# Two-layer trunk of FFN, mLSTM, gated MLP, embedding gate and layer norms

A Trainium2 kernel in Tile, and a series of changes to it. Each change is traced through the code, then its result is given.

The kernel carries 512 tokens of width 1024 through two layers, with the residual in `xt` and its transpose held as two F32R parts, `xh` and `xl`. `Weights` streams the large weights in a fixed order: SP loads one of three raw tiles, ACT copies the high part, and DVE or GpSimd subtracts to get the low part, into six `main` slots or four `rows` slots. PE forms most products as three matmuls in PSUM, with four `ps_up` and four `ps_dn` banks, and ACT and DVE drain them. Tile orders the engines through the accesses to each tile, and the body stands under `tc.manual_schedule()`, so each engine's instructions keep the order of the code. The counts in `free`, the list `held` and the queue `hooks` decide where in that order the next weight tiles and the next turned blocks of `xt` are written.

## The inputs

The reference program's inputs, by name, type and shape:

~~~text
x: float32 [1, 512, 1024]
p: float32 [2, 1, 512, 256]
ln_g: float32 [2, 4, 1024]
ln_b: float32 [2, 4, 1024]
ffn1_wgu: float32 [2, 1024, 5632]
ffn1_wd: float32 [2, 2816, 1024]
ffn2_wgu: float32 [2, 1024, 5632]
ffn2_wd: float32 [2, 2816, 1024]
ml_w_in: float32 [1, 1024, 6152]
ml_b_in: float32 [1, 6152]
ml_conv: float32 [1, 4, 2048]
ml_norm_g: float32 [1, 2048]
ml_w_out: float32 [1, 2048, 1024]
gm_w_in: float32 [1, 1024, 4096]
gm_b_in: float32 [1, 4096]
gm_vn_g: float32 [1, 2048]
gm_vn_b: float32 [1, 2048]
gm_ws: float32 [1, 8, 128, 128]
gm_bs: float32 [1, 8, 128]
gm_w_out: float32 [1, 2048, 1024]
ple_wp: float32 [2, 256, 1024]
ple_wg: float32 [2, 1024, 1024]
ple_bg: float32 [2, 1024]
~~~

## The kernel

This version passes the check below.

~~~python
from collections import deque
from contextlib import ExitStack
import concourse.bass as bass
import concourse.tile as tile
from concourse import mybir
from concourse.masks import make_identity
from concourse._compat import with_exitstack
F32 = mybir.dt.float32
F32R = mybir.dt.float32r
AF = mybir.ActivationFunctionType
OP = mybir.AluOpType
PSUM = bass.MemoryType.PSUM
DRAM = bass.MemoryType.DRAM
P = 128
D = 1024
KB = D // P
SEQ = 512
TB = SEQ // P
DEPTH = 2
HID = 2816
HB = HID // P
HEADS = 4
DQK = 256
DV = 512
QK = HEADS * DQK
INNER = HEADS * DV
HV = DV // 2
CONV = 4
GW = 2 * D
GRP = 8
PLE = 256
ALPHA = (2.0 * DEPTH) ** 0.25
EPS = 1e-5
NEG = -1e30
RAW_BUFS = 3
W_BUFS = 6
class Weights:
    def __init__(self, nc, raw_pool, split_pool):
        self.nc, self.raw_pool = nc, raw_pool
        self.pools = {"main": split_pool, "rows": None}
        self.loads, self.order = [], []
        self.left, self.raws = [], []
        self.next_split = 0
        self.ready = deque()
        self.free = {"main": W_BUFS, "rows": 0, "none": 0}
        self.held = []
    def add(self, *loads, kind="main"):
        first = len(self.loads)
        self.loads.extend(ap for ap, _ in loads)
        self.left.extend(len(views) for _, views in loads)
        for i in range(len(loads[0][1])):
            self.order.extend((first + j, views[i], kind) for j, (_, views) in enumerate(loads))
    def load(self):
        j = len(self.raws)
        if j >= len(self.loads) or (j >= RAW_BUFS and self.left[j - RAW_BUFS]):
            return False
        ap = self.loads[j]
        _, a, b = ap.shape
        raw = self.raw_pool.tile([P, 2048], F32, name="wraw", tag="wraw")
        raw = raw[:, :a * b].rearrange("p (a b) -> p a b", a=a)
        self.nc.sync.dma_start(raw, ap)
        self.raws.append(raw)
        return True
    def fill(self, most=1000, low=None):
        while most and self.next_split < len(self.order):
            j, view, kind = self.order[self.next_split]
            if not self.free[kind]:
                return
            while len(self.raws) <= j:
                self.load()
            raw = self.raws[j][view]
            shape = list(raw.shape)
            hi = self.pools[kind].tile(shape, F32R, name="whi", tag="whi")
            lo = self.pools[kind].tile(shape, F32R, name="wlo", tag="wlo")
            self.nc.scalar.activation(hi, raw, AF.Copy)
            (low or self.nc.vector).tensor_sub(lo, raw, hi.bitcast(F32))
            self.ready.append((hi, lo))
            self.free[kind] -= 1
            self.next_split += 1
            self.left[j] -= 1
            most -= 1
            while self.load():
                pass
    def take(self):
        while not self.ready:
            self.refill()
        return self.ready.popleft()
    def release(self, n=1, kind="main", later=False, low=None):
        if later:
            self.held.extend([kind] * n)
        else:
            self.free[kind] += n
            self.fill(low=low)
    def refill(self, n=1):
        for kind in self.held[:n]:
            self.free[kind] += 1
        del self.held[:n]
        self.fill()
    def open_rows(self, pool, n):
        self.pools["rows"], self.free["rows"] = pool, n
@with_exitstack
def hybrid_trunk(ctx: ExitStack, tc, x, p, ln_g, ln_b, ffn1_wgu, ffn1_wd, ffn2_wgu, ffn2_wd,
                 ml_w_in, ml_b_in, ml_conv, ml_norm_g, ml_w_out,
                 gm_w_in, gm_b_in, gm_vn_g, gm_vn_b, gm_ws, gm_bs, gm_w_out,
                 ple_wp, ple_wg, ple_bg, out):
    nc = tc.nc
    ctx.enter_context(tc.manual_schedule())
    const = ctx.enter_context(tc.tile_pool(name="const", bufs=1))
    raw_pool = ctx.enter_context(tc.tile_pool(name="raw", bufs=RAW_BUFS))
    split_pool = ctx.enter_context(tc.tile_pool(name="split", bufs=W_BUFS))
    act = ctx.enter_context(tc.tile_pool(name="act", bufs=1))
    tmp = ctx.enter_context(tc.tile_pool(name="tmp", bufs=4))
    small = ctx.enter_context(tc.tile_pool(name="small", bufs=4))
    ps_up = ctx.enter_context(tc.tile_pool(name="ps_up", bufs=4, space=PSUM))
    ps_dn = ctx.enter_context(tc.tile_pool(name="ps_dn", bufs=4, space=PSUM))
    dram = ctx.enter_context(tc.tile_pool(name="dram", bufs=1, space=DRAM))
    mm = nc.tensor.matmul
    vec, sca, pool = nc.vector, nc.scalar, nc.gpsimd
    def mm3(ps, st, mv, start, stop):
        mm(ps, st[0], mv[0], start=start, stop=False)
        mm(ps, st[0], mv[1], start=False, stop=False)
        mm(ps, st[1], mv[0], start=False, stop=stop)
    def split(hi, lo, src):
        sca.activation(hi, src, AF.Copy)
        vec.tensor_sub(lo, src, hi.bitcast(F32))
    def up_bank(name):
        return ps_up.tile([P, 512], F32, name=name, tag="up")
    def dn_bank(name):
        return ps_dn.tile([P, 512], F32, name=name, tag="dn")
    def tmp_tile(name):
        return tmp.tile([P, 512], F32, name=name, tag="tmp")
    def row_ap(src, offset, n):
        return bass.AP(tensor=src.tensor, offset=src.offset + offset, ap=[[0, P], [1, n]])
    W = Weights(nc, raw_pool, split_pool)
    cols2 = [(slice(None), slice(None), slice(0, P)), (slice(None), slice(None), slice(P, 2 * P))]
    rows2 = [(slice(None), slice(0, 1)), (slice(None), slice(1, 2))]
    half4 = [(slice(None), slice(0, 2)), (slice(None), slice(2, 4))]
    def kp(w):
        return w.rearrange("(kb p) c -> p kb c", p=P)
    def w_cols(w, c0):
        return kp(w)[:, :, c0:c0 + 2 * P]
    def add_pairs(w, a0, b0):
        W.add((w_cols(w, a0), cols2), (w_cols(w, b0), cols2))
    def add_rows(w, kb, n, kind="main"):
        for k in range(kb, kb + n, 2):
            W.add((kp(w)[:, k:k + 2, :], rows2), kind=kind)
    def add_wide(w, c0, kind="main"):
        for k in (0, 4):
            W.add((kp(w)[:, k:k + 4, c0:c0 + 512], half4), kind=kind)
    FFN_CHUNKS = [2, 4, 4, 4, 4, 4]
    def ffn_weights(wgu, wd):
        at = 0
        for c, n in enumerate(FFN_CHUNKS):
            for b in range(n):
                if at in (0, HB - 1):
                    for c0 in (at * P, HID + at * P):
                        W.add((kp(wgu)[:, :, c0:c0 + P], [slice(None)]))
                elif at % 2:
                    add_pairs(wgu, at * P, HID + at * P)
                at += 1
                if b == 0 and c:
                    add_rows(wd, at - 1 - FFN_CHUNKS[c - 1], FFN_CHUNKS[c - 1], "rows")
        add_rows(wd, at - FFN_CHUNKS[-1], FFN_CHUNKS[-1], "rows")
    def ml_weights():
        win, wout = ml_w_in[0], ml_w_out[0]
        def o_w(h):
            add_rows(wout, 4 * h, 4)
        for h in range(HEADS):
            W.add((w_cols(win, h * DQK), cols2))
            W.add((w_cols(win, QK + h * DQK), cols2))
            add_wide(win, 2 * QK + h * DV)
            z0 = 2 * QK + INNER + h * DV
            W.add((w_cols(win, z0), cols2))
            W.add((w_cols(win, z0 + 2 * P), cols2))
            if h:
                o_w(h - 1)
        o_w(HEADS - 1)
    def gm_weights():
        win, wout = gm_w_in[0], gm_w_out[0]
        for c in range(4):
            add_wide(win, GW + c * 512)
        for b in range(16):
            if b in (0, 15):
                W.add((kp(win)[:, :, b * P:(b + 1) * P], [slice(None)]))
            elif b % 2:
                W.add((w_cols(win, b * P), cols2))
            if b and b % 4 == 0:
                add_rows(wout, b - 4, 4)
        add_rows(wout, 12, 4)
    def ple_weights(i):
        add_rows(ple_wp[i], 0, 2)
        add_wide(ple_wg[i], 0)
        add_wide(ple_wg[i], 512, "rows")
    ffn_weights(ffn1_wgu[0], ffn1_wd[0])
    ml_weights()
    ffn_weights(ffn2_wgu[0], ffn2_wd[0])
    ple_weights(0)
    ffn_weights(ffn1_wgu[1], ffn1_wd[1])
    gm_weights()
    ffn_weights(ffn2_wgu[1], ffn2_wd[1])
    ple_weights(1)
    xt = act.tile([P, TB, D], F32, name="xt")
    xh = act.tile([P, KB, SEQ], F32R, name="xh")
    xl = act.tile([P, KB, SEQ], F32R, name="xl")
    for t in range(TB):
        nc.sync.dma_start(xt[:, t], x[0, t * P:(t + 1) * P, :])
        if t:
            W.load()
    ident = const.tile([P, P], F32, name="ident")
    make_identity(nc, ident)
    eps_pow = const.tile([P, 1], F32, name="eps_pow")
    vec.memset(eps_pow, -0.5)
    def xs(kb, t0, t1):
        return xh[:, kb, t0:t1], xl[:, kb, t0:t1]
    def turn_x(t, bank=dn_bank):
        for g in range(2):
            ps = bank("xps").rearrange("p (k c) -> p k c", k=4)
            for k in range(4):
                kb = 4 * g + k
                nc.tensor.transpose(ps[:, k], xt[:, t, kb * P:(kb + 1) * P], ident)
            dst = (slice(None), slice(4 * g, 4 * g + 4), slice(t * P, (t + 1) * P))
            sca.activation(xh[dst], ps, AF.Copy)
            vec.tensor_sub(xl[dst], ps, xh[dst].bitcast(F32))
    NCOL = 160
    cols = const.tile([P, NCOL], F32, name="cols")
    col_at = {}
    def load_columns():
        srcs = [("conv", ml_conv[0].rearrange("j (a c) -> (j a) c", c=P)),
                ("b_qk", ml_b_in[0, :2 * QK].rearrange("(a c) -> a c", c=P)),
                ("b_z", ml_b_in[0, 2 * QK + INNER:2 * QK + 2 * INNER].rearrange("(a c) -> a c", c=P)),
                ("norm_g", ml_norm_g[0].rearrange("(a c) -> a c", c=P)),
                ("b_u", gm_b_in[0, :GW].rearrange("(a c) -> a c", c=P)),
                ("vn_g", gm_vn_g[0].rearrange("(a c) -> a c", c=P)),
                ("vn_b", gm_vn_b[0].rearrange("(a c) -> a c", c=P))]
        at, tiles = 0, []
        for name, ap in srcs:
            col_at[name] = at
            n = ap.shape[0]
            done = 0
            while done < n:
                t, r = divmod(at, P)
                if t == len(tiles):
                    tiles.append(tmp.tile([P, P], F32, name=f"prow{t}", tag="pad", bufs=3))
                m = min(n - done, P - r)
                sca.dma_start(tiles[t][r:r + m], ap[done:done + m])
                done += m
                at += m
        assert at == NCOL
        def turn():
            ps = dn_bank("colps")
            for t, rows in enumerate(tiles):
                m = min(P, NCOL - t * P)
                nc.tensor.transpose(ps[:, t * P:t * P + m], rows[:m], ident[:m, :m])
            vec.tensor_copy(cols, ps[:, :NCOL])
        return turn
    gwh = const.tile([P, KB, 8], F32R, name="gwh")
    gwl = const.tile([P, KB, 8], F32R, name="gwl")
    gbias = const.tile([2 * HEADS, 1], F32, name="gbias")
    tri = const.tile([P, P], F32, name="tri")
    ones_r = const.tile([P, P], F32R, name="ones_r")
    all_ones = ones_r.bitcast(F32)
    def load_gates():
        o = 2 * QK + 2 * INNER
        graw = small.tile([P, KB, 8], F32, name="graw", bufs=1)
        sca.dma_start(graw, kp(ml_w_in[0])[:, :, o:])
        sca.dma_start(gbias, ml_b_in[0, o:].rearrange("(a c) -> a c", c=1))
        def finish():
            vec.tensor_copy(gwh, graw)
            vec.tensor_sub(gwl, graw, gwh.bitcast(F32))
        vec.memset(all_ones, 1.0)
        pool.affine_select(out=tri, in_=all_ones, pattern=[[1, P]], compare_op=OP.is_ge, fill=0.0, base=0,
                           channel_multiplier=-1)
        return finish
    def col(name, i):
        c = col_at[name] + i
        return cols[:, c:c + 1]
    class Norm:
        def __init__(self, layer, k, out=None):
            self.out = out
            self.g_bc = act.tile([P, D], F32, name="g_bc", tag="g_bc")
            self.b_bc = act.tile([P, D], F32, name="b_bc", tag="b_bc")
            o = (layer * 4 + k) * D
            sca.dma_start(self.g_bc, row_ap(ln_g, o, D))
            sca.dma_start(self.b_bc, row_ap(ln_b, o, D))
        def stats(self, t, i, n):
            if i == 0:
                self.st = small.tile([P, n, 6], F32, name="st", tag=f"st{n}")
            vec.bn_stats(self.st[:, i], xt[:, t, i * D // n:(i + 1) * D // n])
        def apply(self, t, shared=False):
            y = xt[:, t]
            mv = small.tile([P, 2], F32, name="mv", tag="mv")
            vec.bn_aggr(mv, self.st)
            rs = small.tile([P, 2], F32, name="rs", tag="rs")
            vec.tensor_scalar(rs[:, 0:1], mv[:, 1:2], EPS, None, op0=OP.add)
            pool.tensor_tensor(rs[:, 1:2], rs[:, 0:1], eps_pow, op=OP.pow)
            mean, rstd = mv[:, 0:1], rs[:, 1:2]
            for h in range(2):
                c = slice(h * 512, (h + 1) * 512)
                if shared and h:
                    pool.tensor_scalar(y[:, c], y[:, c], mean, rstd, op0=OP.subtract, op1=OP.mult)
                    pool.tensor_mul(y[:, c], y[:, c], self.g_bc[:, c])
                    pool.tensor_add(y[:, c], y[:, c], self.b_bc[:, c])
                else:
                    vec.scalar_tensor_tensor(y[:, c], y[:, c], mean, self.g_bc[:, c], op0=OP.subtract, op1=OP.mult)
                    vec.scalar_tensor_tensor(y[:, c], y[:, c], rstd, self.b_bc[:, c], op0=OP.mult, op1=OP.add)
                if self.out is not None:
                    nc.sync.dma_start(self.out[0, t * P:(t + 1) * P, c], y[:, c])
    def residual(t, half, ps, first):
        dst = xt[:, t, half * 512:(half + 1) * 512]
        if first:
            vec.scalar_tensor_tensor(dst, dst, ALPHA, ps, op0=OP.mult, op1=OP.add)
        else:
            vec.tensor_add(dst, dst, ps)
    hooks = []
    def run_hook():
        if hooks:
            hooks.pop(0)()
    def set_hooks():
        hooks.extend([lambda: turn_x(TB - 2), lambda: turn_x(TB - 1), lambda: W.refill(3)])
    def down(hs, first, norm=None, kind="main"):
        n = len(hs)
        ws = []
        for t in range(TB):
            banks = [dn_bank("dps"), dn_bank("dps")]
            for k in range(n):
                if k == len(ws):
                    ws.append(W.take())
                if norm is not None and t >= 2 and k == 1:
                    turn_x(t - 2, up_bank)
                st = [a[:, t * P:(t + 1) * P] for a in hs[k]]
                for half, ps in enumerate(banks):
                    mv = [a[:, 0, half * 512:(half + 1) * 512] for a in ws[k]]
                    mm3(ps, st, mv, k == 0, k == n - 1)
                if t == TB - 1:
                    if norm is None:
                        W.release(1, kind)
                    elif kind == "main":
                        W.release(later=k > 0, low=pool)
            for half, ps in enumerate(banks):
                residual(t, half, ps, first)
                if norm is not None:
                    norm.stats(t, half, 2)
            if norm is not None:
                norm.apply(t, t < TB - 1)
        if norm is not None:
            set_hooks()
    def up(ps, w, t0=0, t1=SEQ):
        for kb in range(KB):
            mm3(ps[:, t0:t1], [a[:, kb] for a in w], xs(kb, t0, t1), kb == 0, kb == KB - 1)
    def up_staged(n):
        banks = [up_bank("sup") for _ in range(n)]
        ws = []
        for ps in banks:
            ws.append(W.take())
            up(ps, ws[-1], 0, 256)
            if len(ws) < n:
                run_hook()
        for ps, w in zip(banks, ws):
            up(ps, w, 256, SEQ)
        return banks
    def up_tokens(t, ws, ps, c=slice(0, 512), hook=None, release=None):
        for kb in range(KB):
            if kb // 2 == len(ws):
                ws.append(W.take())
            if kb == 2 and hook is not None:
                hook()
            mm3(ps, xs(kb, t * P, (t + 1) * P), [a[:, kb % 2, c] for a in ws[kb // 2]], kb == 0, kb == KB - 1)
            if t == TB - 1 and kb % 2:
                (release or W.release)()
    def new_h(pool):
        return (pool.tile([P, SEQ], F32R, name="hh", tag="hh"), pool.tile([P, SEQ], F32R, name="hl", tag="hl"))
    def ffn(layer, k, prepare=None):
        with tc.tile_pool(name="hpool", bufs=5) as hpool, tc.tile_pool(name="rows", bufs=4) as rows:
            W.open_rows(rows, 4)
            if prepare is not None:
                prepare(hpool)
            banks = deque(up_staged(3))
            staged = len(banks)
            def project():
                if banks:
                    return banks.popleft()
                ps = up_bank("fps")
                up(ps, W.take())
                return ps
            pending = None
            for c, n in enumerate(FFN_CHUNKS):
                hs = []
                for b in range(n):
                    sg, hf = tmp_tile("sg"), tmp_tile("hf")
                    pg = project()
                    sca.activation(sg, pg, AF.Silu)
                    W.release()
                    pu = project()
                    vec.scalar_tensor_tensor(hf, sg, 0.5, pu, op0=OP.mult, op1=OP.mult)
                    h = new_h(hpool)
                    split(h[0], h[1], hf)
                    hs.append(h)
                    W.release()
                    run_hook()
                    if b == 0 and pending is not None:
                        down(pending, c == 1, kind="rows")
                pending = hs
            down(pending, False, Norm(layer, k), kind="rows")
            W.open_rows(None, 0)
    def mlstm():
        b_in = ml_b_in
        with tc.tile_pool(name="ml", bufs=1) as mp:
            rows_d = dram.tile([HEADS, SEQ], F32, name="rows_d")
            reach = mp.tile([P, 4, TB, HEADS], F32, name="reach")
            floor = mp.tile([P, TB, HEADS], F32, name="floor")
            gt = mp.tile([P, 9, TB, HEADS], F32, name="gt")
            ig, lf, bc = (gt[:, i] for i in (0, 1, 2))
            gr = {}
            def flat(a):
                return a.rearrange("p a b -> p (a b)")
            def gate_products():
                ps = up_bank("gps")
                for kb in range(KB):
                    mm3(ps[:2 * HEADS], (gwh[:, kb], gwl[:, kb]), xs(kb, 0, SEQ), kb == 0, kb == KB - 1)
                g = tmp.tile([2 * HEADS, SEQ], F32, name="grow", tag="pad", bufs=3)
                sca.activation(g, ps[:2 * HEADS], AF.Identity, bias=gbias)
                gr["g"] = g
            def gate_logs():
                ps = up_bank("gcol")[:, :TB * 2 * HEADS].rearrange("p (t c) -> p t c", t=TB)
                for t in range(TB):
                    nc.tensor.transpose(ps[:, t], gr["g"][:, t * P:(t + 1) * P], ident[:2 * HEADS, :2 * HEADS])
                fg, e, z, z2, q = (gt[:, i] for i in range(4, 9))
                vec.tensor_copy(ig, ps[:, :, 0:HEADS])
                vec.tensor_copy(fg, ps[:, :, HEADS:])
                vec.scalar_tensor_tensor(e, fg, -1.0, fg, op0=OP.mult, op1=OP.max)
                sca.activation(e, e, AF.Exp, scale=-1.0)
                vec.tensor_scalar(z, e, 2.0, None, op0=OP.add)
                vec.reciprocal(z, z)
                vec.tensor_mul(z, z, e)
                vec.tensor_mul(z2, z, z)
                n = 8
                vec.tensor_scalar(q, z2, 1.0 / (2 * n + 1), None, op0=OP.mult)
                for i in range(n - 1, 0, -1):
                    vec.scalar_tensor_tensor(q, q, 1.0 / (2 * i + 1), z2, op0=OP.add, op1=OP.mult)
                vec.scalar_tensor_tensor(q, q, 1.0, z, op0=OP.add, op1=OP.mult)
                vec.tensor_scalar(fg, fg, 0.0, None, op0=OP.min)
                vec.scalar_tensor_tensor(lf, q, -2.0, fg, op0=OP.mult, op1=OP.add)
            def gate_sums():
                ps = dn_bank("gsum")
                n = TB * HEADS
                mm(ps[:, :n], tri, flat(lf), start=True, stop=True)
                mm(ps[:, n:2 * n], all_ones, flat(lf), start=True, stop=True)
                rows = [up_bank("irow"), up_bank("frow")]
                for src, dst in zip((ig, lf), rows):
                    for j in range(TB):
                        nc.tensor.transpose(dst[:HEADS, j * P:(j + 1) * P], src[:, j], ident)
                tot = gt[:, 3]
                vec.tensor_copy(flat(bc), ps[:, :n])
                vec.tensor_copy(flat(tot), ps[:, n:2 * n])
                m = tmp.tile([HEADS, SEQ], F32, name="mrow", tag="pad", bufs=3)
                irow = tmp.tile([HEADS, SEQ], F32, name="irow_s", tag="pad", bufs=3)
                sca.activation(irow, rows[0][:HEADS], AF.Copy)
                vec.tensor_tensor_scan(m, rows[1][:HEADS], irow, 0.0, op0=OP.add, op1=OP.max)
                gr["m"] = m
                vec.tensor_sub(reach[:, 0], ig, bc)
                vec.tensor_add(reach[:, 1], reach[:, 0], tot)
                vec.tensor_add(reach[:, 2, 0:2], reach[:, 1, 0:2], tot[:, 1:3])
                vec.tensor_add(reach[:, 3, 0:1], reach[:, 2, 0:1], tot[:, 2:3])
            def gate_rows():
                brow, mcol = up_bank("brow"), dn_bank("mcol")
                m = gr["m"]
                for j in range(TB):
                    nc.tensor.transpose(brow[:HEADS, j * P:(j + 1) * P], bc[:, j], ident)
                for j in range(TB):
                    nc.tensor.transpose(mcol[:, j * HEADS:(j + 1) * HEADS], m[:, j * P:(j + 1) * P],
                                        ident[:HEADS, :HEADS])
                r = tmp.tile([HEADS, SEQ], F32, name="rrow", tag="pad", bufs=3)
                vec.tensor_sub(r, brow[:HEADS], m)
                nc.gpsimd.dma_start(rows_d, r)
                sca.activation(flat(floor), mcol[:, :TB * HEADS], AF.Exp, scale=-1.0)
            def big(tag, dt, name):
                return mp.tile([P, 4, SEQ], dt, name=name, tag=tag)
            def project_qk(h, between=()):
                qh, ql = big("A", F32R, "qh"), big("B", F32R, "ql")
                banks = deque(up_staged(3) if hooks else ())
                for i in range(4):
                    if banks:
                        ps = banks.popleft()
                    else:
                        ps = up_bank("qps")
                        up(ps, W.take())
                    ch = (i // 2 * QK + h * DQK) // P + i % 2
                    pad = tmp.tile([P, SEQ + 4], F32, name="pad", tag="pad", bufs=3)
                    vec.memset(pad[:, 0:3], 0.0)
                    sca.activation(pad[:, 3:3 + SEQ], ps, AF.Identity, bias=col("b_qk", ch))
                    acc = tmp_tile("acc")
                    vec.tensor_scalar(acc, pad[:, 0:SEQ], col("conv", ch), None, op0=OP.mult)
                    for j in range(1, CONV):
                        vec.scalar_tensor_tensor(acc, pad[:, j:j + SEQ], col("conv", j * 16 + ch), acc,
                                                 op0=OP.mult, op1=OP.add)
                    sca.activation(acc, acc, AF.Silu)
                    split(qh[:, i], ql[:, i], acc)
                    W.release()
                    run_hook()
                    if i % 2 and i // 2 < len(between):
                        between[i // 2]()
                return qh, ql
            def project_v(h, between=()):
                ws = []
                vb = tmp.tile([P, DV], F32, name="vb", tag="tmp")
                sca.dma_start(vb, row_ap(b_in, 2 * QK + h * DV, DV))
                vh = mp.tile([P, TB, DV + 2], F32R, name="vh", tag="vh")
                vl = mp.tile([P, TB, DV], F32R, name="vl", tag="vl")
                vec.memset(vh[:, :, HV:HV + 2].bitcast(F32), 1.0)
                for t in range(TB):
                    ps = dn_bank("vps")
                    up_tokens(t, ws, ps)
                    vf = tmp_tile("vf")
                    vec.tensor_add(vf, ps, vb)
                    split(vh[:, t, :HV], vl[:, t, :HV], vf[:, :HV])
                    split(vh[:, t, HV + 2:], vl[:, t, HV:], vf[:, HV:])
                    if t < len(between) and between[t]:
                        between[t]()
                return vh, vl
            def project_z(h, sz, i):
                ps = up_bank("zps")
                up(ps, W.take())
                sca.activation(sz[:, i], ps, AF.Sigmoid, bias=col("b_z", h * 4 + i))
                vec.tensor_scalar(sz[:, i], sz[:, i], col("norm_g", h * 4 + i), None, op0=OP.mult)
                W.release()
            def load_row(h):
                rt = mp.tile([P, SEQ], F32, name="rbc", tag="rbc")
                nc.gpsimd.dma_start(rt, bass.AP(tensor=rows_d.tensor, offset=rows_d.offset + h * SEQ,
                                                ap=[[0, P], [1, SEQ]]))
                return rt
            def scores(h, qk, rt):
                qh, ql = qk
                res = []
                for j in range(TB):
                    n = SEQ - j * P
                    ps = (dn_bank if j % 2 else up_bank)("sps")
                    s = slice(j * P, (j + 1) * P)
                    for e in range(2):
                        mm3(ps[:, :n], (qh[:, 2 + e, s], ql[:, 2 + e, s]),
                            (qh[:, e, j * P:], ql[:, e, j * P:]), e == 0, e == 1)
                    ex = tmp.tile([P, n], F32, name="ex", tag="pad", bufs=3)
                    pool.affine_select(out=ex[:, :P], in_=rt[:, s], pattern=[[1, P]], compare_op=OP.is_ge,
                                       fill=NEG, base=0, channel_multiplier=-1)
                    for d in range(TB - j):
                        src = ex[:, :P] if d == 0 else rt[:, (j + d) * P:(j + d + 1) * P]
                        sca.activation(ex[:, d * P:(d + 1) * P], src, AF.Exp, bias=reach[:, d, j, h:h + 1])
                    sf = tmp_tile("sf")
                    vec.scalar_tensor_tensor(sf[:, :n], ps[:, :n], DQK ** -0.5, ex, op0=OP.mult, op1=OP.mult)
                    sh = mp.tile([P, n], F32R, name="sh", tag=f"sh{j}")
                    sl = mp.tile([P, n], F32R, name="sl", tag=f"sl{j}")
                    split(sh, sl, sf[:, :n])
                    res.append((sh, sl))
                return res
            def mix(h, ss, v):
                vh, vl = v
                hn = big("A", F32, "hn")
                for t in reversed(range(TB)):
                    bank = up_bank if t >= 2 else dn_bank
                    pa, pb = bank("nps"), bank("nps")
                    for j in range(t + 1):
                        s = slice((t - j) * P, (t - j + 1) * P)
                        sh, sl = ss[j]
                        first, last = j == 0, j == t
                        mm(pa[:, :HV + 2], sh[:, s], vh[:, j, :HV + 2], start=first, stop=False)
                        mm(pa[:, :HV], sh[:, s], vl[:, j, :HV], start=False, stop=False)
                        mm(pa[:, :HV + 2], sl[:, s], vh[:, j, :HV + 2], start=False, stop=last)
                        mm(pb[:, :HV], sh[:, s], vh[:, j, HV + 2:], start=first, stop=False)
                        mm(pb[:, :HV], sh[:, s], vl[:, j, HV:], start=False, stop=False)
                        mm(pb[:, :HV], sl[:, s], vh[:, j, HV + 2:], start=False, stop=last)
                    r = small.tile([P, 6], F32, name="hr", tag="hr")
                    den = pa[:, HV:HV + 1]
                    st = small.tile([P, 2, 6], F32, name="hst", tag="st")
                    vec.bn_stats(st[:, 0], pa[:, :HV])
                    vec.tensor_scalar(r[:, 0:1], den, -1.0, floor[:, t, h:h + 1], op0=OP.mult, op1=OP.max)
                    vec.tensor_max(r[:, 0:1], r[:, 0:1], den)
                    vec.bn_stats(st[:, 1], pb[:, :HV])
                    vec.reciprocal(r[:, 1:2], r[:, 0:1])
                    vec.tensor_mul(r[:, 2:3], r[:, 1:2], r[:, 1:2])
                    mv = small.tile([P, 2], F32, name="hmv", tag="mv")
                    vec.bn_aggr(mv, st)
                    vec.tensor_scalar(r[:, 3:4], mv[:, 1:2], r[:, 2:3], EPS, op0=OP.mult, op1=OP.add)
                    pool.tensor_tensor(r[:, 4:5], r[:, 3:4], eps_pow, op=OP.pow)
                    vec.tensor_mul(r[:, 5:6], r[:, 4:5], r[:, 1:2])
                    for e, ps in enumerate((pa, pb)):
                        vec.tensor_scalar(hn[:, t, e * HV:(e + 1) * HV], ps[:, :HV], mv[:, 0:1], r[:, 5:6],
                                          op0=OP.subtract, op1=OP.mult)
                return hn
            def gate_turn(h, hn, sz):
                hh, hl = big("hh", F32R, "hh"), big("hl", F32R, "hl")
                for t in range(TB):
                    ps = (dn_bank if t % 2 else up_bank)("hps").rearrange("p (k c) -> p k c", k=4)
                    for i in range(4):
                        nc.tensor.transpose(ps[:, i], hn[:, t, i * P:(i + 1) * P], ident)
                    s = slice(t * P, (t + 1) * P)
                    hf = tmp_tile("hzf").rearrange("p (k c) -> p k c", k=4)
                    vec.tensor_mul(hf, ps, sz[:, :, s])
                    split(hh[:, :, s], hl[:, :, s], hf)
                return [(hh[:, i], hl[:, i]) for i in range(4)]
            prev = None
            for h in range(HEADS):
                if h == 0:
                    qk = project_qk(h, (gate_products,))
                    v = project_v(h, (gate_logs, None, gate_sums, gate_rows))
                    rt = load_row(h)
                else:
                    rt = load_row(h)
                    qk = project_qk(h)
                    v = project_v(h)
                ss = scores(h, qk, rt)
                sz = big("B", F32, "sz")
                for i in range(2):
                    project_z(h, sz, i)
                hn = mix(h, ss, v)
                for i in range(2, 4):
                    project_z(h, sz, i)
                if prev is not None:
                    down(prev, h == 1)
                prev = gate_turn(h, hn, sz)
            down(prev, False, Norm(0, 1))
    def gmlp():
        with tc.tile_pool(name="gm", bufs=1) as mp, tc.tile_pool(name="ghpool", bufs=4) as hpool:
            vf = mp.tile([P, TB, GW], F32, name="gvf")
            wsh = mp.tile([P, GRP, P], F32R, name="wsh")
            wsl = mp.tile([P, GRP, P], F32R, name="wsl")
            wsts = [hpool.tile([P, 4, P], F32, name="wst", tag="hh") for _ in range(2)]
            for a in range(2):
                sca.dma_start(wsts[a], gm_ws[0, 4 * a:4 * a + 4].rearrange("g t s -> t g s"))
            def spatial_weights():
                rsum = act.tile([P, GRP, P], F32, name="rsum", tag="g_bc")
                bsb = act.tile([P, GRP, P], F32, name="bsb", tag="b_bc")
                sca.dma_start(bsb.rearrange("p g c -> p (g c)"), row_ap(gm_bs, 0, GRP * P))
                for a in range(2):
                    wst = wsts[a]
                    ps = up_bank("wsps").rearrange("p (k c) -> p k c", k=4)
                    for k in range(4):
                        nc.tensor.transpose(ps[:, k], wst[:, k], ident)
                    s = slice(4 * a, 4 * a + 4)
                    sca.activation(wsh[:, s], ps, AF.Copy)
                    vec.tensor_sub(wsl[:, s], ps, wsh[:, s].bitcast(F32))
                vec.memset(wsh[64:128, :, 0:64].bitcast(F32), 0.0)
                vec.memset(wsl[64:128, :, 0:64].bitcast(F32), 0.0)
                return rsum, bsb
            def spatial_sums(rsum):
                for a in range(2):
                    s = slice(4 * a, 4 * a + 4)
                    ps = up_bank("rsps")
                    mm(ps, ones_r, wsh[:, s].rearrange("p g c -> p (g c)"), start=True, stop=False)
                    mm(ps, ones_r, wsl[:, s].rearrange("p g c -> p (g c)"), start=False, stop=True)
                    vec.tensor_copy(rsum[:, s].rearrange("p g c -> p (g c)"), ps)
            st = mp.tile([P, TB, 4, 6], F32, name="gst")
            for c in range(4):
                ws = []
                vb = tmp.tile([P, 512], F32, name="gvb", tag="tmp")
                sca.dma_start(vb, row_ap(gm_b_in, GW + c * 512, 512))
                for t in range(TB):
                    if t:
                        run_hook()
                    ps = dn_bank("gvps")
                    up_tokens(t, ws, ps)
                    dst = vf[:, t, c * 512:(c + 1) * 512]
                    vec.tensor_add(dst, ps, vb)
                    sca.activation(dst, dst, AF.Gelu)
                    vec.bn_stats(st[:, t, c], dst)
                    if c == 3:
                        mv = small.tile([P, 2], F32, name="gmv", tag="mv")
                        vec.bn_aggr(mv, st[:, t])
                        rs = small.tile([P, 2], F32, name="grs", tag="rs")
                        vec.tensor_scalar(rs[:, 0:1], mv[:, 1:2], EPS, None, op0=OP.add)
                        pool.tensor_tensor(rs[:, 1:2], rs[:, 0:1], eps_pow, op=OP.pow)
                        vec.tensor_scalar(vf[:, t], vf[:, t], mv[:, 0:1], rs[:, 1:2], op0=OP.subtract, op1=OP.mult)
                if c == 1:
                    rsum, bsb = spatial_weights()
                if c == 2:
                    spatial_sums(rsum)
            def gate_u(b):
                ps = up_bank("gups")
                up(ps, W.take())
                uf = tmp.tile([P, SEQ], F32, name="guf", tag="pad", bufs=3)
                sca.activation(uf, ps, AF.Gelu, bias=col("b_u", b))
                return uf
            def split_v(b):
                if b % 2:
                    vh, vl = (tmp.tile([P, TB, P], F32R, name="gv", tag="tmp") for _ in range(2))
                else:
                    vh = mp.tile([P, TB, P], F32R, name="gvh", tag="gvh")
                    vl = mp.tile([P, TB, P], F32R, name="gvl", tag="gvl")
                split(vh, vl, vf[:, :, b * P:(b + 1) * P])
                return vh, vl
            def spatial(b, uf, v):
                vh, vl = v
                g = b // 2
                ps = up_bank("sps")
                for t in range(TB):
                    mm3(ps[:, t * P:(t + 1) * P], (vh[:, t], vl[:, t]), (wsh[:, g], wsl[:, g]), True, True)
                add = mp.tile([P, P], F32, name="gadd", tag="gadd", bufs=2)
                vec.scalar_tensor_tensor(add, rsum[:, g], col("vn_b", b), bsb[:, g], op0=OP.mult, op1=OP.add)
                hf = tmp_tile("ghf")
                vec.scalar_tensor_tensor(hf.rearrange("p (t c) -> p t c", t=TB), ps.rearrange("p (t c) -> p t c", t=TB),
                                         col("vn_g", b), add[:, None, :].to_broadcast([P, TB, P]),
                                         op0=OP.mult, op1=OP.add)
                vec.tensor_mul(hf, hf, uf)
                h = new_h(hpool)
                split(h[0], h[1], hf)
                return h
            vs = deque([split_v(0), split_v(1)])
            us = deque([gate_u(0)])
            W.release()
            hs = []
            for b in range(16):
                last = b % 4 == 3
                if not last:
                    us.append(gate_u(b + 1))
                hs.append(spatial(b, us.popleft(), vs.popleft()))
                if b + 2 < 16:
                    vs.append(split_v(b + 2))
                if not last:
                    W.release()
                else:
                    if b + 1 < 16:
                        us.append(gate_u(b + 1))
                        W.release()
                    down(hs, b == 3, Norm(1, 1) if b == 15 else None)
                    hs = []
    def ffn_ple(i, last):
        with tc.tile_pool(name="ple", bufs=1) as ple_pool:
            ph = ple_pool.tile([P, 2, SEQ], F32R, name="ph")
            pl = ple_pool.tile([P, 2, SEQ], F32R, name="pl")
            def turn_p(hpool):
                pts = [hpool.tile([P, 2, PLE], F32, name="pt", tag="hh") for _ in range(2)]
                for e, pt in enumerate(pts):
                    sca.dma_start(pt, p[i, 0, e * 256:(e + 1) * 256].rearrange("(t p) c -> p t c", p=P))
                def turn():
                    for k in range(2):
                        ps = dn_bank("ptp")
                        for t in range(TB):
                            nc.tensor.transpose(ps[:, t * P:(t + 1) * P], pts[t // 2][:, t % 2, k * P:(k + 1) * P],
                                                ident)
                        sca.activation(ph[:, k], ps, AF.Copy)
                        vec.tensor_sub(pl[:, k], ps, ph[:, k].bitcast(F32))
                hooks.append(turn)
            ffn(i, 2, turn_p)
            with tc.tile_pool(name="ple2", bufs=1) as mp, tc.tile_pool(name="rows", bufs=4) as rows:
                W.open_rows(rows, 4)
                bg = mp.tile([P, D], F32, name="bgb")
                sca.dma_start(bg, row_ap(ple_bg, i * D, D))
                pw = mp.tile([P, TB, D], F32, name="pw")
                ws = [W.take(), W.take()]
                for t in range(TB):
                    for half in range(2):
                        ps = up_bank("pwp")
                        for k in range(2):
                            s = slice(t * P, (t + 1) * P)
                            mm3(ps, (ph[:, k, s], pl[:, k, s]), [a[:, 0, half * 512:(half + 1) * 512] for a in ws[k]],
                                k == 0, k == 1)
                        sca.activation(pw[:, t, half * 512:(half + 1) * 512], ps, AF.Copy)
                    run_hook()
                W.release(2)
                while hooks:
                    run_hook()
                norm = Norm(i, 3, out if last else None)
                ws = [[], []]
                def release():
                    W.release(later=bool(W.held) or last, low=pool)
                    if not W.held:
                        W.held.append("none")
                for t in range(TB):
                    n = 4 if last and t == TB - 1 else 2
                    m = D // n
                    for e in range(n):
                        half, c = e * m // 512, slice(e * m, (e + 1) * m)
                        ps = dn_bank("gps")[:, :m]
                        turn = (lambda: turn_x(t - 1, up_bank)) if half and t and not last else None
                        up_tokens(t, ws[half], ps, slice(e * m % 512, e * m % 512 + m), turn,
                                  release if (e + 1) * m == 512 else lambda: None)
                        g = tmp_tile("pg")[:, :m]
                        vec.tensor_add(g, ps, bg[:, c])
                        sca.activation(g, g, AF.Sigmoid)
                        vec.tensor_mul(g, g, pw[:, t, c])
                        vec.scalar_tensor_tensor(xt[:, t, c], xt[:, t, c], ALPHA, g, op0=OP.mult, op1=OP.add)
                        norm.stats(t, e, n)
                    norm.apply(t)
                W.open_rows(None, 0)
                if not last:
                    hooks.extend([lambda: None, lambda: turn_x(TB - 1), lambda: W.refill(4)])
    turn_x(0)
    turn_x(1)
    W.fill(3)
    hooks.extend([lambda: turn_x(2), lambda: turn_x(3), W.fill, load_columns(), load_gates()])
    ffn(0, 0)
    mlstm()
    ffn_ple(0, False)
    ffn(1, 0)
    gmlp()
    ffn_ple(1, True)
_INS = ['x', 'p', 'ln_g', 'ln_b', 'ffn1_wgu', 'ffn1_wd', 'ffn2_wgu', 'ffn2_wd',
        'ml_w_in', 'ml_b_in', 'ml_conv', 'ml_norm_g', 'ml_w_out',
        'gm_w_in', 'gm_b_in', 'gm_vn_g', 'gm_vn_b', 'gm_ws', 'gm_bs', 'gm_w_out',
        'ple_wp', 'ple_wg', 'ple_bg']
def kernel(**inputs):
    import numpy as _np
    import concourse.bacc as _bacc
    import concourse.tile as _tile
    from concourse import mybir as _mybir
    from concourse.bass_utils import run_bass_kernel_spmd as _run
    nc = _bacc.Bacc("TRN2", target_bir_lowering=False, num_devices=1)
    arrays, args = {}, []
    for name in _INS:
        a = _np.ascontiguousarray(inputs[name])
        arrays[f"in_{name}_dram"] = a
        args.append(nc.dram_tensor(f"in_{name}_dram", a.shape, _mybir.dt.from_np(a.dtype), kind="ExternalInput").ap())
    args.append(nc.dram_tensor("out_0_dram", (1, SEQ, D), F32, kind="ExternalOutput").ap())
    with _tile.TileContext(nc) as tc:
        hybrid_trunk(tc, *args)
    r = _run(nc, [arrays], core_ids=[0])
    return r.results[0]["out_0_dram"]
~~~

## The check

Each version is built for the chip and then run in the instruction-level simulator with its race detector on. The run must end, and the outputs must be finite and agree with the reference within bounds. A version can fail by a data race (a PSUM bank conflict among them), a semaphore race, a deadlock, NaN or inf, wrong values, a read of memory that it has not written, or a refusal by the build. The simulator fills memory that was never written with NaN and refuses most reads of bytes that still belong to an earlier tile. Tile gives a tile its slot at its first write; tiles of one tag take their slots in the order in which the code first writes them, while other ready work may be reordered; a deadlock over slots is found when the kernel is built.

## Change 1, to the kernel above

~~~diff
--- before.py
+++ after.py
@@ -315,9 +315,12 @@
     def run_hook():
         if hooks:
             hooks.pop(0)()
+    def last_turn():
+        turn_x(TB - 1)
+        W.refill(4)
     def set_hooks():
-        hooks.extend([lambda: turn_x(TB - 2), lambda: turn_x(TB - 1), lambda: W.refill(3)])
-    def down(hs, first, norm=None, kind="main"):
+        hooks.extend([lambda: turn_x(TB - 2), last_turn])
+    def down(hs, first, norm=None, kind="main", low=None):
         n = len(hs)
         ws = []
         for t in range(TB):
@@ -325,8 +328,11 @@
             for k in range(n):
                 if k == len(ws):
                     ws.append(W.take())
-                if norm is not None and t >= 2 and k == 1:
-                    turn_x(t - 2, up_bank)
+                if norm is not None and k == 1:
+                    if t >= 2:
+                        turn_x(t - 2, up_bank)
+                    if t:
+                        norm.apply(t - 1, True)
                 st = [a[:, t * P:(t + 1) * P] for a in hs[k]]
                 for half, ps in enumerate(banks):
                     mv = [a[:, 0, half * 512:(half + 1) * 512] for a in ws[k]]
~~~

The change merges the last two entries of `set_hooks` into `last_turn` with `W.refill(4)`, adds a `low` parameter to `down`, and calls `norm.apply(t - 1, True)` at `k == 1`. Two things are to be checked: whether `last_turn` runs before any read of the last block of `xh` and `xl`, and whether each block of `xt` is normalised exactly once per `Norm`.

A `down` with a norm ends in `set_hooks`, which queues `turn_x(TB - 2)` and then `last_turn`. `up_staged(3)` multiplies tokens 0 to 255 for three weights and calls `run_hook` after the first and the second, so both entries have run before its second pass reads tokens 256 to 511. In `gmlp` the hook runs ahead of blocks 1 and 2, so block 3 is turned before `t = 3`. `ffn_ple` empties the queue before its gate products. `W.refill(4)` finds at most three held entries and takes those. This place holds.

The end of every `t` in `down` still calls `norm.apply(t, t < TB - 1)`. At the next `t`, `k == 1` adds `norm.apply(t - 1, True)`, and every `down` with a norm has four `k`. Blocks 0, 1 and 2 are therefore normalised twice and block 3 once.

`self.st` is replaced only by `norm.stats`, after the `k` loop. The second call thus subtracts the mean of the block before normalisation and applies its scale, gain and bias again. `turn_x` hands these blocks on, and the output is wrong.

Verdict: it gives wrong values.

Result: the version gave wrong values.

~~~text
output 0 (1, 512, 1024): relative error 5.696e-01 (under 2e-2 is asked for); farthest at (0, 351, 340): 3.060699462890625 for -0.36475318670272827
~~~

## Change 2, to the kernel above

This one passes the check and is taken as given; some later changes start from it.

~~~diff
--- before.py
+++ after.py
@@ -42,7 +42,7 @@
         self.left, self.raws = [], []
         self.next_split = 0
         self.ready = deque()
-        self.free = {"main": W_BUFS, "rows": 0, "none": 0}
+        self.free = {"main": W_BUFS, "rows": 0}
         self.held = []
     def add(self, *loads, kind="main"):
         first = len(self.loads)
@@ -286,7 +286,7 @@
             if i == 0:
                 self.st = small.tile([P, n, 6], F32, name="st", tag=f"st{n}")
             vec.bn_stats(self.st[:, i], xt[:, t, i * D // n:(i + 1) * D // n])
-        def apply(self, t, shared=False):
+        def apply(self, t):
             y = xt[:, t]
             mv = small.tile([P, 2], F32, name="mv", tag="mv")
             vec.bn_aggr(mv, self.st)
@@ -296,13 +296,8 @@
             mean, rstd = mv[:, 0:1], rs[:, 1:2]
             for h in range(2):
                 c = slice(h * 512, (h + 1) * 512)
-                if shared and h:
-                    pool.tensor_scalar(y[:, c], y[:, c], mean, rstd, op0=OP.subtract, op1=OP.mult)
-                    pool.tensor_mul(y[:, c], y[:, c], self.g_bc[:, c])
-                    pool.tensor_add(y[:, c], y[:, c], self.b_bc[:, c])
-                else:
-                    vec.scalar_tensor_tensor(y[:, c], y[:, c], mean, self.g_bc[:, c], op0=OP.subtract, op1=OP.mult)
-                    vec.scalar_tensor_tensor(y[:, c], y[:, c], rstd, self.b_bc[:, c], op0=OP.mult, op1=OP.add)
+                vec.scalar_tensor_tensor(y[:, c], y[:, c], mean, self.g_bc[:, c], op0=OP.subtract, op1=OP.mult)
+                vec.scalar_tensor_tensor(y[:, c], y[:, c], rstd, self.b_bc[:, c], op0=OP.mult, op1=OP.add)
                 if self.out is not None:
                     nc.sync.dma_start(self.out[0, t * P:(t + 1) * P, c], y[:, c])
     def residual(t, half, ps, first):
@@ -341,7 +336,7 @@
                 if norm is not None:
                     norm.stats(t, half, 2)
             if norm is not None:
-                norm.apply(t, t < TB - 1)
+                norm.apply(t)
         if norm is not None:
             set_hooks()
     def up(ps, w, t0=0, t1=SEQ):
@@ -358,15 +353,15 @@
         for ps, w in zip(banks, ws):
             up(ps, w, 256, SEQ)
         return banks
-    def up_tokens(t, ws, ps, c=slice(0, 512), hook=None, release=None):
+    def up_tokens(t, ws, ps, c=slice(0, 512), hook=None, release=True):
         for kb in range(KB):
             if kb // 2 == len(ws):
                 ws.append(W.take())
             if kb == 2 and hook is not None:
                 hook()
             mm3(ps, xs(kb, t * P, (t + 1) * P), [a[:, kb % 2, c] for a in ws[kb // 2]], kb == 0, kb == KB - 1)
-            if t == TB - 1 and kb % 2:
-                (release or W.release)()
+            if t == TB - 1 and kb % 2 and release:
+                W.release()
     def new_h(pool):
         return (pool.tile([P, SEQ], F32R, name="hh", tag="hh"), pool.tile([P, SEQ], F32R, name="hl", tag="hl"))
     def ffn(layer, k, prepare=None):
@@ -533,7 +528,7 @@
                 res = []
                 for j in range(TB):
                     n = SEQ - j * P
-                    ps = (dn_bank if j % 2 else up_bank)("sps")
+                    ps = dn_bank("sps")
                     s = slice(j * P, (j + 1) * P)
                     for e in range(2):
                         mm3(ps[:, :n], (qh[:, 2 + e, s], ql[:, 2 + e, s]),
@@ -588,7 +583,7 @@
             def gate_turn(h, hn, sz):
                 hh, hl = big("hh", F32R, "hh"), big("hl", F32R, "hl")
                 for t in range(TB):
-                    ps = (dn_bank if t % 2 else up_bank)("hps").rearrange("p (k c) -> p k c", k=4)
+                    ps = up_bank("hps").rearrange("p (k c) -> p k c", k=4)
                     for i in range(4):
                         nc.tensor.transpose(ps[:, i], hn[:, t, i * P:(i + 1) * P], ident)
                     s = slice(t * P, (t + 1) * P)
@@ -599,8 +594,8 @@
             prev = None
             for h in range(HEADS):
                 if h == 0:
-                    qk = project_qk(h, (gate_products,))
-                    v = project_v(h, (gate_logs, None, gate_sums, gate_rows))
+                    qk = project_qk(h, (gate_products, gate_logs))
+                    v = project_v(h, (None, gate_sums, gate_rows))
                     rt = load_row(h)
                 else:
                     rt = load_row(h)
@@ -759,10 +754,6 @@
                     run_hook()
                 norm = Norm(i, 3, out if last else None)
                 ws = [[], []]
-                def release():
-                    W.release(later=bool(W.held) or last, low=pool)
-                    if not W.held:
-                        W.held.append("none")
                 for t in range(TB):
                     n = 4 if last and t == TB - 1 else 2
                     m = D // n
@@ -771,7 +762,7 @@
                         ps = dn_bank("gps")[:, :m]
                         turn = (lambda: turn_x(t - 1, up_bank)) if half and t and not last else None
                         up_tokens(t, ws[half], ps, slice(e * m % 512, e * m % 512 + m), turn,
-                                  release if (e + 1) * m == 512 else lambda: None)
+                                  half == 0 and (e + 1) * m == 512)
                         g = tmp_tile("pg")[:, :m]
                         vec.tensor_add(g, ps, bg[:, c])
                         sca.activation(g, g, AF.Sigmoid)
@@ -781,7 +772,7 @@
                     norm.apply(t)
                 W.open_rows(None, 0)
                 if not last:
-                    hooks.extend([lambda: None, lambda: turn_x(TB - 1), lambda: W.refill(4)])
+                    hooks.append(lambda: turn_x(TB - 1))
     turn_x(0)
     turn_x(1)
     W.fill(3)
~~~

## Change 3, on top of change 2

~~~diff
--- before.py
+++ after.py
@@ -409,14 +409,14 @@
             def flat(a):
                 return a.rearrange("p a b -> p (a b)")
             def gate_products():
-                ps = up_bank("gps")
+                ps = dn_bank("gps")
                 for kb in range(KB):
                     mm3(ps[:2 * HEADS], (gwh[:, kb], gwl[:, kb]), xs(kb, 0, SEQ), kb == 0, kb == KB - 1)
                 g = tmp.tile([2 * HEADS, SEQ], F32, name="grow", tag="pad", bufs=3)
                 sca.activation(g, ps[:2 * HEADS], AF.Identity, bias=gbias)
                 gr["g"] = g
             def gate_logs():
-                ps = up_bank("gcol")[:, :TB * 2 * HEADS].rearrange("p (t c) -> p t c", t=TB)
+                ps = dn_bank("gcol")[:, :TB * 2 * HEADS].rearrange("p (t c) -> p t c", t=TB)
                 for t in range(TB):
                     nc.tensor.transpose(ps[:, t], gr["g"][:, t * P:(t + 1) * P], ident[:2 * HEADS, :2 * HEADS])
                 fg, e, z, z2, q = (gt[:, i] for i in range(4, 9))
~~~

The change takes the PSUM tiles of `gate_products` and `gate_logs` from `dn_bank` instead of `up_bank`. Two things are to be checked: whether `gps` and `gcol` are drained before the rotation of the four `ps_dn` slots needs them again, and whether no first write of a later `dn` tile, such as `vps` or `gsum`, waits on a reader that stands behind it.

The hooks inside `up_staged(3)` turn blocks 2 and 3 through four `xps` tiles of `dn`, each read by a Copy and a `tensor_sub` ahead of the gates. `gate_products` then follows `i = 1` of `project_qk`, and `gate_logs` follows `i = 3`; the channels themselves use only `up` banks. `gps` gathers 24 matmuls in its own bank and is read by the Identity activation into `g`. `gcol` receives four transposes and is read by the two `vec.tensor_copy` lines into `ig` and `fg`. Both are drained inside their own functions, before `project_v` starts.

From there the `dn` tiles are first written as `gps`, `gcol`, `vps` of blocks 0 and 1, `gsum`, `vps` of block 2, `mcol`, `vps` of block 3. The first four take the slots of `xps`. The next four need the slots of `gps`, `gcol` and the first two `vps`, in that order. Their readers are the Identity, the two copies and the `vec.tensor_add(vf, ps, vb)` of blocks 0 and 1. Each stands in the code before the tile that needs the slot, and none reads a later `dn` tile, so no wait points backwards.

Verdict: it passes the check.

Result: the version passed the check.

## Change 4, on top of change 2

~~~diff
--- before.py
+++ after.py
@@ -329,8 +329,8 @@
                 if t == TB - 1:
                     if norm is None:
                         W.release(1, kind)
-                    elif kind == "main":
-                        W.release(later=k > 0, low=pool)
+                    else:
+                        W.release(1, kind, later=k > 0, low=pool)
             for half, ps in enumerate(banks):
                 residual(t, half, ps, first)
                 if norm is not None:
~~~

The change makes the `down` that carries a norm call `W.release` for both kinds, at once for `k == 0` and through `held` for later `k`. Two things are to be checked: whether every `rows` tile that `fill` then makes is read before its pool closes, and whether `free["rows"]` matches the open pool's slots when `refill` returns the held entries.

In `ffn(0, 0)` the extra counts do nothing: `main` entries come next, and `open_rows` overwrites the count before any `rows` entry. In `ffn_ple(0, False)` the six `main` tiles of `ple_weights` are already filled when the FFN's last `down` reaches `t = 3`. Its release at `k == 0` sets `free["rows"]` to 1, so `fill` writes the first `rows` tile of `ple_wg`, here r0, into the FFN's pool. r0 is read by `up_tokens` of half 1, after that pool closes.

The three held entries return in the hook `W.refill(3)`, making 7 for the new pool's four slots. The first tile this fill writes is r1. `ple2` and the new `rows` have the sizes of `hpool` and the old `rows`, 20 and 32 KiB. Over 150 of about 208 usable KiB (the Trainium skill, SBUF page) stay taken, so they lie on the old bytes.

r1 must wait for r0's last reader, at `t = 3`. On PE that stands behind `kb = 2` of `t = 0`, which reads r1. The raw tile of r0 and r1 stays held with two more, all three, and the next load waits forever.

Verdict: it deadlocks.

Result: the version deadlocked.

~~~text
DeadlockException: Deadlock detected!
Tile wraw_8715 (needed by I-8716, InstDMACopy from kernel.py::61) is waiting for a slot of tag 'wraw' (without tag= or offset=, a tile's tag is its name) of pool 'raw' (bufs=3); all of that tag's slots are held by wraw_8290, wraw_8358, wraw_8426.
If the tiles on a line above must be live at the same time, raise bufs= for their tag or give some of them another tag.
  line 803, in kernel: with _tile.TileContext(nc) as tc:
~~~

## Change 5, on top of change 2

~~~diff
--- before.py
+++ after.py
@@ -353,7 +353,7 @@
         for ps, w in zip(banks, ws):
             up(ps, w, 256, SEQ)
         return banks
-    def up_tokens(t, ws, ps, c=slice(0, 512), hook=None, release=True):
+    def up_tokens(t, ws, ps, c=slice(0, 512), hook=None, kind="main", release=True):
         for kb in range(KB):
             if kb // 2 == len(ws):
                 ws.append(W.take())
@@ -361,7 +361,7 @@
                 hook()
             mm3(ps, xs(kb, t * P, (t + 1) * P), [a[:, kb % 2, c] for a in ws[kb // 2]], kb == 0, kb == KB - 1)
             if t == TB - 1 and kb % 2 and release:
-                W.release()
+                W.release(1, kind)
     def new_h(pool):
         return (pool.tile([P, SEQ], F32R, name="hh", tag="hh"), pool.tile([P, SEQ], F32R, name="hl", tag="hl"))
     def ffn(layer, k, prepare=None):
@@ -762,7 +762,7 @@
                         ps = dn_bank("gps")[:, :m]
                         turn = (lambda: turn_x(t - 1, up_bank)) if half and t and not last else None
                         up_tokens(t, ws[half], ps, slice(e * m % 512, e * m % 512 + m), turn,
-                                  half == 0 and (e + 1) * m == 512)
+                                  ("main", "rows")[half], (e + 1) * m % 512 == 0)
                         g = tmp_tile("pg")[:, :m]
                         vec.tensor_add(g, ps, bg[:, c])
                         sca.activation(g, g, AF.Sigmoid)
~~~

The change gives `up_tokens` a `kind` that it passes to `W.release`, and `ffn_ple` now releases `main` slots for the first half and `rows` slots for the second. Two things are to be checked: whether the condition `(e + 1) * m % 512 == 0` releases each weight only after its last read, and whether any `rows` tile filled after such a release is read while its pool is open.

With `m = 512` the condition is true for `e` = 0 and 1, and with `m = 256` for `e` = 1 and 3. `up_tokens` acts on it only at `t == TB - 1`, after an odd `kb`, so each weight is returned behind its last matmul.

In `ffn_ple(0, False)` the first two `rows` releases write `wd` rows 0 and 1 of the next FFN into a pool that then closes. They are read by the first `down` of `ffn(1, 0)`, before the new pool's first tile, so no bytes clash there. The count does: `open_rows(rows, 4)` counts four empty slots, and that `down` returns two more, 6 for four slots.

Later chunks take four and return four. The surplus lies idle while a gate tile without a `main` slot comes next. In block 18 up 21 is filled and row 18 follows directly, while rows 14 to 17 hold all four slots. Its Copy waits, its `tensor_sub` waits on DVE, and `residual` stands behind that. `t` = 0 and 1 use the four `dn` banks, `t = 2` gets none, and PE never reaches row 14's last read at `t = 3`. The raw tile of rows 18 and 19 stays held as well.

Verdict: it deadlocks.

Result: the version deadlocked.

~~~text
DeadlockException: Deadlock detected!
Tile whi_10988 (needed by I-10990, InstActivation from kernel.py::75) is waiting for a slot of tag 'whi' (without tag= or offset=, a tile's tag is its name) of pool 'rows' (bufs=4); all of that tag's slots are held by whi_10762, whi_10766, whi_10772, whi_10776.
Tile wraw_10996 (needed by I-10997, InstDMACopy from kernel.py::61) is waiting for a slot of tag 'wraw' (without tag= or offset=, a tile's tag is its name) of pool 'raw' (bufs=3); all of that tag's slots are held by wraw_10916, wraw_10950, wraw_10986.
Tile dps_11054 (needed by I-11056, InstMatmult from kernel.py::120) is waiting for a slot of tag 'dn' of pool 'ps_dn' (bufs=4); all of that tag's slots are held by dps_10998, dps_10999, dps_11026, dps_11027.
[cut]
~~~

## Change 6, to the kernel above

~~~diff
--- before.py
+++ after.py
@@ -414,14 +414,14 @@
             def flat(a):
                 return a.rearrange("p a b -> p (a b)")
             def gate_products():
-                ps = up_bank("gps")
+                ps = dn_bank("gps")
                 for kb in range(KB):
                     mm3(ps[:2 * HEADS], (gwh[:, kb], gwl[:, kb]), xs(kb, 0, SEQ), kb == 0, kb == KB - 1)
                 g = tmp.tile([2 * HEADS, SEQ], F32, name="grow", tag="pad", bufs=3)
                 sca.activation(g, ps[:2 * HEADS], AF.Identity, bias=gbias)
                 gr["g"] = g
             def gate_logs():
-                ps = up_bank("gcol")[:, :TB * 2 * HEADS].rearrange("p (t c) -> p t c", t=TB)
+                ps = dn_bank("gcol")[:, :TB * 2 * HEADS].rearrange("p (t c) -> p t c", t=TB)
                 for t in range(TB):
                     nc.tensor.transpose(ps[:, t], gr["g"][:, t * P:(t + 1) * P], ident[:2 * HEADS, :2 * HEADS])
                 fg, e, z, z2, q = (gt[:, i] for i in range(4, 9))
~~~

The change allocates `gps` in `gate_products` and `gcol` in `gate_logs` with `dn_bank` where `up_bank` was used. Two things are to be checked: whether `gcol`, now first written between the `vps` tiles of `project_v`, finds a `ps_dn` slot whose readers do not depend on it, and whether `gps` is read into `g` before its slot is needed again.

`project_v` runs `gate_logs` after block 0, `gate_sums` after block 2 and `gate_rows` after block 3. With `gps` written in `project_qk`, the `dn` tiles come as `gps`, `vps` of block 0, `gcol`, `vps` of blocks 1 and 2, `gsum`, `vps` of block 3, `mcol`. Before them stand four `xps` tiles from `turn_x(2)` and `turn_x(3)`, read by Copies and subtractions that lie ahead of the second pass of `up_staged`. `gcol` is the third tile after those and takes one of their slots; none of those readers uses a gate value. Its own readers are the two `vec.tensor_copy` lines right after its four transposes, and its slot is needed next by `vps` of block 3.

`gps` collects 24 matmuls over eight `kb`, and `sca.activation(g, ps[:2 * HEADS], AF.Identity, bias=gbias)` in the same function reads it. The fifth tile of the sequence, `vps` of block 2, is the first to need that slot, two blocks of `project_v` later. `gsum` and `mcol` follow on the slots of `vps` 0 and 1, read by `vec.tensor_add(vf, ps, vb)` before. Every slot is drained by lines ahead of its next first write.

Verdict: it passes the check.

Result: the version passed the check.
